# A change to a kernel

A Trainium2 kernel in Tile. Each change is traced through the code before it is run; then its result is given, and at the end why.

## The inputs

From the reference program:

~~~python
D_MODEL = 1024
BATCH = 1
SEQ = 512
DEPTH = 1
PLE_DIM = 256
BRANCH_WIDTH = 512
N_BRANCH = 3
SSM_WIDTH = BRANCH_WIDTH
SSM_GROUP = 16
SSM_GROUPS = SSM_WIDTH // SSM_GROUP
SSM_STATE = 64
DT_MIN = 1e-3
DT_MAX = 1e-1
CONV_WIDTH = BRANCH_WIDTH
CONV_TAPS = 3
HEAD_DIM = 64
N_Q_HEADS = BRANCH_WIDTH // HEAD_DIM
N_KV_HEADS = 2
GQA_GROUP = N_Q_HEADS // N_KV_HEADS
ATTN_WIDTH = N_Q_HEADS * HEAD_DIM
KV_WIDTH = N_KV_HEADS * HEAD_DIM
WINDOW = 128
BLOCK = WINDOW
ATTN_SCALE = 1.0 / math.sqrt(HEAD_DIM)
REL_BUCKETS = 32
REL_MAX_DIST = 128
FFN_HIDDEN = -(-8 * D_MODEL // (3 * 256)) * 256
RMS_EPS = 1e-6
IN_SIZES = (SSM_WIDTH, CONV_WIDTH, CONV_WIDTH, CONV_WIDTH, ATTN_WIDTH, KV_WIDTH, KV_WIDTH, N_BRANCH * D_MODEL)
IN_WIDTH = SSM_WIDTH + 3 * CONV_WIDTH + ATTN_WIDTH + 2 * KV_WIDTH + N_BRANCH * D_MODEL
kernel_name = "hybrid_s5_shortconv_swa_gated_trunk"
~~~

The reference program's inputs, by name, type and shape:

~~~text
x: float32 [1, 512, 1024]
p: float32 [1, 1, 512, 256]
rel_bias: float32 [32, 8]
norm_mix: float32 [1, 1024]
w_in: float32 [1, 1024, 5888]
ssm_lambda_re: float32 [1, 32, 64]
ssm_lambda_im: float32 [1, 32, 64]
ssm_b_re: float32 [1, 32, 64, 16]
ssm_b_im: float32 [1, 32, 64, 16]
ssm_c_re: float32 [1, 32, 16, 64]
ssm_c_im: float32 [1, 32, 16, 64]
ssm_d: float32 [1, 512]
ssm_log_dt: float32 [1, 32]
ssm_w_glu: float32 [1, 512, 512]
conv_w: float32 [1, 3, 512]
attn_sinks: float32 [1, 8]
w_branch: float32 [1, 3, 512, 1024]
w_out: float32 [1, 1024, 1024]
norm_ffn: float32 [1, 1024]
w_ffn_in: float32 [1, 1024, 5632]
w_ffn_out: float32 [1, 2816, 1024]
norm_ple: float32 [1, 1024]
w_ple_gate: float32 [1, 1024, 1024]
w_ple_proj: float32 [1, 256, 1024]
norm_final: float32 [1024]
~~~

## The kernel

This version passes the check below. Parts that the changes do not touch are left out, as marked.

~~~python
import math
from collections import deque
from contextlib import ExitStack
import concourse.bass as bass
import concourse.tile as tile
from concourse import mybir
from concourse._compat import with_exitstack
F32 = mybir.dt.float32
F32R = mybir.dt.float32r
I32 = mybir.dt.int32
AF = mybir.ActivationFunctionType
ALU = mybir.AluOpType
PSUM = bass.MemoryType.PSUM
DRAM = bass.MemoryType.DRAM
T = 512
D = 1024
KD = D // 128
FFN = 2816
EPS = 1e-6
NEG = -1.0e30
MAGIC = 12582912.0
TWO_PI_DN = 6.28318500518798828125
# ... lines 23 to 26 left out
C_ID = 0
C_OH = 128
C_CI = 512
C_CM = 576
C_KI = 640
C_SG = 649
C_SP = 650
C_HP = 651
C_NH = 652
C_N = 656
def _const_table():
# ... lines 38 to 49 left out
        else:
            c[32, C_OH + e] = NEG
    c[:, C_CI:C_CI + 64] = np.arange(64, dtype=np.float32)
    c[:, C_CM:C_CM + 64] = 1.0
    c[:, C_CM] = 0.0
    c[:, C_KI:C_KI + 9] = 8.0 - np.arange(9, dtype=np.float32)
    c[:64, C_SG] = -1.0
    c[64:, C_SG] = 1.0
    c[:, C_SP] = c[:, C_SG] * np.float32(TWO_PI_DN)
    c[:, C_HP] = np.float32(math.pi / 2)
    c[:, C_NH] = -0.5
    return c
@with_exitstack
def hybrid_trunk_kernel(
    ctx: ExitStack,
    tc: tile.TileContext,
    x, p, rel_bias, norm_mix, w_in, lam_re, lam_im, b_re, b_im, c_re, c_im, ssm_d, log_dt,
    w_glu, conv_w, sinks, w_branch, w_out, norm_ffn, w_ffn_in, w_ffn_out, norm_ple,
    w_ple_gate, w_ple_proj, norm_final, cst_in, out,
):
    nc = tc.nc
    pe, act, dve, pool, sp = nc.tensor, nc.scalar, nc.vector, nc.gpsimd, nc.sync
    x2 = x[0]
    out2 = out[0]
    ctx.enter_context(tc.manual_schedule(engines={mybir.EngineType.PE}))
    def open_pool(stack, name, bufs=1, **kw):
        return stack.enter_context(tc.tile_pool(name=name, bufs=bufs, **kw))
    const = open_pool(ctx, "const")
    gainp = open_pool(ctx, "gain")
    rawp = open_pool(ctx, "raw", 2)
    hla = open_pool(ctx, "hla", 4)
    hpool = open_pool(ctx, "hT")
    sm = open_pool(ctx, "sm", 4)
    dram = open_pool(ctx, "dram", space=DRAM)
    psz = open_pool(ctx, "psz", 5, space=PSUM)
    pst = open_pool(ctx, "pst", 3, space=PSUM)
    def ps_z():
        return psz.tile([128, 512], F32, tag="z", name="z")
    def ps_t():
        return pst.tile([128, 512], F32, tag="t", name="t")
    cst = const.tile([128, C_N], F32, tag="cst", name="cst")
    ident = cst[:, C_ID:C_ID + 128]
    def ccol(i, n=1):
        return cst[:, i:i + n]
    halves = []
    slabs = []
    def add_slab(ap, k, n, axis):
        s = len(slabs)
        slabs.append(dict(ap=ap, k=k, n=n, raw=None))
        cnt = 2 if k * n == 2048 else 1
        for i in range(cnt):
            halves.append(dict(s=s, i=i, cnt=cnt, axis=axis, hl=None))
    def kn(ap):
        return ap.rearrange("(k p) n -> p k n", p=128)
    W_IN = w_in[0]
    add_slab(kn(w_ple_proj[0]), 2, 1024, "n")
    Z_ORDER = [0, 2, 20, 16, 18, 8, 12, 4, 10, 14, 6]
    for c in Z_ORDER:
        add_slab(kn(W_IN[:, c * 128:c * 128 + 256]), 8, 256, "n")
    def add_gate(r, pair):
        c0 = 2816 + r * 1024 + pair * 256
        add_slab(kn(W_IN[:, c0:c0 + 256]), 8, 256, "n")
    def add_branch(r, pair):
        add_slab(kn(w_branch[0, r][:, pair * 256:pair * 256 + 256]), 4, 256, "n")
# ... lines 114 to 118 left out
    add_slab(kn(w_glu[0]), 4, 512, "n")
    add_gate(0, 1)
    add_branch(0, 0)
    add_branch(0, 1)
    for pair in (2, 3):
        add_gate(0, pair)
        add_branch(0, pair)
    for n in range(2):
        for kk in range(2):
            add_slab(kn(w_out[0][kk * 512:kk * 512 + 512, n * 512:n * 512 + 512]), 4, 512, "k")
    CHUNKS = [(0, 8), (8, 8), (16, 6)]
    for h0, hn in CHUNKS:
        for j in range(h0, h0 + hn, 2):
            for ab in range(2):
                c0 = ab * FFN + j * 128
                add_slab(kn(w_ffn_in[0][:, c0:c0 + 256]), 8, 256, "n")
        for n in range(2):
            for k0 in range(0, hn, 4):
                kq = min(4, hn - k0)
                r0 = (h0 + k0) * 128
                add_slab(kn(w_ffn_out[0][r0:r0 + kq * 128, n * 512:n * 512 + 512]), kq, 512, "k")
    for n in range(2):
        for kk in range(2):
            add_slab(kn(w_ple_gate[0][kk * 512:kk * 512 + 512, n * 512:n * 512 + 512]), 4, 512, "k")
    state = dict(split=0, load=0, next=0, slot=0, pools=[hla] * 4)
    def emit_load():
        s = slabs[state["load"]]
        state["load"] += 1
        t = rawp.tile([128, 2048], F32, tag="raw", name="raw")
        v = t[:, 0:s["k"] * s["n"]].rearrange("p (k n) -> p k n", k=s["k"])
        sp.dma_start(out=v, in_=s["ap"])
        s["raw"] = v
    def emit_split():
        h = halves[state["split"]]
        state["split"] += 1
        while state["load"] <= h["s"]:
            emit_load()
        s = slabs[h["s"]]
        k, n, i = s["k"], s["n"], h["i"]
        if h["cnt"] == 1:
            src = s["raw"]
        elif h["axis"] == "n":
            n //= 2
            src = s["raw"][:, :, i * n:(i + 1) * n]
        else:
            k //= 2
            src = s["raw"][:, i * k:(i + 1) * k, :]
        pl = state["pools"][state["slot"] % len(state["pools"])]
        state["slot"] += 1
        hi = pl.tile([128, 1024], F32R, tag="hi", name="hi").rearrange("p (k n) -> p k n", k=k)
        lo = pl.tile([128, 1024], F32R, tag="lo", name="lo").rearrange("p (k n) -> p k n", k=k)
        act.copy(out=hi, in_=src)
        dve.tensor_tensor(lo, src, hi.bitcast(F32), ALU.subtract)
        h["hl"] = (hi, lo)
        nxt = h["s"] + 2
        while state["load"] < min(nxt, len(slabs)):
            emit_load()
    def ensure(h):
        while state["split"] <= min(h, len(halves) - 1):
            emit_split()
    LOOK = [3]
    def take():
        h = state["next"]
        state["next"] += 1
        ensure(h + LOOK[0])
        return halves[h]["hl"]
    def split_ap(src, hi, lo):
        act.copy(out=hi, in_=src)
        dve.tensor_tensor(lo, src, hi.bitcast(F32), ALU.subtract)
    def mm3(ps, wh, wl, ah, al, first, last):
        pe.matmul(ps, wh, ah, start=first, stop=False)
        pe.matmul(ps, wh, al, start=False, stop=False)
        pe.matmul(ps, wl, ah, start=False, stop=last)
    peq = deque()
    def pump():
        if peq:
            peq.popleft()()
        if len(peq) > 6:
            peq.popleft()()
    def flush():
        while peq:
            peq.popleft()()
    def gemm_T(ps, hl, m0, ah, al, kn_, t0=0, t1=T):
        hi, lo = hl
        for k in range(kn_):
            mm3(ps[:, t0:t1], hi[:, k, m0:m0 + 128], lo[:, k, m0:m0 + 128],
                ah[:, k, t0:t1], al[:, k, t0:t1], k == 0, k == kn_ - 1)
            pump()
    bg = []
    def step():
        flush()
        for g in list(bg):
            try:
                next(g)
            except StopIteration:
                bg.remove(g)
    def drain():
        while bg or peq:
            step()
    def rstd_of(xt, junk):
        ss = sm.tile([128, 1], F32, tag="ss", name="ss")
        act.activation(out=junk, in_=xt, func=AF.Square, accum_out=ss)
        ms = sm.tile([128, 1], F32, tag="ms", name="ms")
        dve.tensor_scalar(ms, ss, 1.0 / D, EPS, ALU.mult, ALU.add)
        rs = sm.tile([128, 1], F32, tag="rs", name="rs")
        pool.tensor_tensor(rs, ms, ccol(C_NH), ALU.pow)
        return rs
    def norm_pre(np_, xt, gain):
        xn = np_.tile([128, D], F32, tag="xn", name="xn")
        rs = rstd_of(xt, xn)
        dve.scalar_tensor_tensor(xn, xt, rs, gain, ALU.mult, ALU.mult)
        return xn
    def norm_post(xn, dh, dl, t):
        for b in range(2):
            pt = ps_t()
            for k in range(4):
                pe.transpose(pt[:, k * 128:(k + 1) * 128], xn[:, (4 * b + k) * 128:(4 * b + k + 1) * 128], ident)
            v = pt.rearrange("p (k t) -> p k t", k=4)
            split_ap(v, dh[:, 4 * b:4 * b + 4, t * 128:(t + 1) * 128], dl[:, 4 * b:4 * b + 4, t * 128:(t + 1) * 128])
    def load_gain(v):
        g = gainp.tile([128, D], F32, tag="g", name="g")
        sp.dma_start(out=g, in_=v.partition_broadcast(128))
        return g
    def h_tiles():
        a = hpool.tile([128, KD, T], F32R, tag="h", name="h")
        b = hpool.tile([128, KD, T], F32R, tag="l", name="l")
        return a, b
    pp_d = dram.tile([T, D], F32, tag="pp", name="pp")
    su_d = dram.tile([512, 512], F32, tag="su", name="su")
    sy_d = dram.tile([512, 512], F32, tag="sy", name="sy")
    tb_d = dram.tile([128, 4 * 1536], F32, tag="tb", name="tb")
    bi_d = dram.tile([8, 384], F32, tag="bi", name="bi")
    pre = const.tile([128, 32, 9], F32, tag="pre", name="pre")
    pim = const.tile([128, 32, 9], F32, tag="pim", name="pim")
    mag8 = const.tile([128, 32], F32, tag="mag8", name="mag8")
    sink_b = const.tile([128, 8], F32, tag="sinkb", name="sink_b")
    vecs = const.tile([128, 16], F32, tag="vecs", name="vecs")
    ph1 = ExitStack()
    yp = open_pool(ph1, "yhl", 2, reuse_waits="tile")
    def y_tiles():
        a = yp.tile([128, 4, T], F32R, tag="yh", name="yh")
        b = yp.tile([128, 4, T], F32R, tag="yl", name="yl")
        return a, b
    st = ExitStack()
    stp = open_pool(st, "st", 2)
    pt_all = stp.tile([128, 4, 256], F32, tag="pin", name="pin", bufs=1)
    sp.dma_start(out=ident, in_=cst_in[:, C_ID:C_ID + 128])
    sp.dma_start(out=pt_all, in_=p[0, 0].rearrange("(t p) n -> p t n", p=128))
    emit_load()
    xts = []
    for t in range(4):
        xt = stp.tile([128, D], F32, tag="x", name="xt", bufs=3)
        sp.dma_start(out=xt, in_=x2[t * 128:(t + 1) * 128, :])
        xts.append(xt)
        if t == 0:
            sp.dma_start(out=cst[:, 128:C_N], in_=cst_in[:, 128:C_N])
            gain = load_gain(norm_mix[0])
    hTh, hTl = h_tiles()
    pTh = stp.tile([128, 2, T], F32R, tag="pth", name="pth", bufs=1)
    pTl = stp.tile([128, 2, T], F32R, tag="ptl", name="ptl", bufs=1)
    for k in range(2):
        pt = ps_t()
        for t in range(4):
            pe.transpose(pt[:, t * 128:(t + 1) * 128], pt_all[:, t, k * 128:(k + 1) * 128], ident)
        split_ap(pt, pTh[:, k], pTl[:, k])
    ensure(1)
    hl0, hl1 = halves[0]["hl"], halves[1]["hl"]
    state["next"] = 2
    xns = []
    def pp_tile(t):
        xns.append(norm_pre(stp, xts[t], gain))
        po = stp.tile([128, D], F32, tag="po", name="po")
        for n, (wh, wl) in enumerate((hl0, hl1)):
            ps = ps_z()
            for k in range(2):
                a, b = pTh[:, k, t * 128:(t + 1) * 128], pTl[:, k, t * 128:(t + 1) * 128]
                pe.matmul(ps, a, wh[:, k], start=(k == 0), stop=False)
                pe.matmul(ps, a, wl[:, k], start=False, stop=False)
                pe.matmul(ps, b, wh[:, k], start=False, stop=(k == 1))
            if n == 0:
                act.copy(out=po[:, 0:512], in_=ps)
            else:
                dve.tensor_copy(po[:, 512:1024], ps)
        sp.dma_start(out=pp_d[t * 128:(t + 1) * 128, :], in_=po)
    def post0(t):
        norm_post(xns[t], hTh, hTl, t)
    pp_tile(0)
    pp_tile(1)
    ensure(3)
    pp_tile(2)
    post0(0)
    pp_tile(3)
    post0(1)
    ensure(5)
    def exp_small(tp, o, xin, shp):
        xc = tp.tile(shp, F32, tag="e_xc", name="e_xc")
        tt = tp.tile(shp, F32, tag="e_tt", name="e_tt")
        nn = tp.tile(shp, F32, tag="e_n", name="e_n")
        r = tp.tile(shp, F32, tag="e_r", name="e_r")
        q = tp.tile(shp, F32, tag="e_q", name="e_q")
        sh = tp.tile(shp, I32, tag="e_sh", name="e_sh")
        m = MAGIC + 127.0
        dve.tensor_scalar(xc, xin, -87.0, 88.0, ALU.max, ALU.min)
        dve.tensor_scalar(tt, xc, 1.4426950408889634, m, ALU.mult, ALU.add)
        dve.tensor_scalar(nn, tt, -m, None, ALU.add)
        dve.tensor_scalar(sh, tt.bitcast(I32), 23, None, ALU.logical_shift_left)
        dve.scalar_tensor_tensor(r, nn, -0.693359375, xc, ALU.mult, ALU.add)
        dve.scalar_tensor_tensor(r, nn, 2.12194440e-4, r, ALU.mult, ALU.add)
        dve.tensor_scalar(q, r, 1.0 / 5040.0, 1.0 / 720.0, ALU.mult, ALU.add)
        dve.tensor_tensor(q, q, r, ALU.mult)
        for c in (1.0 / 120.0, 1.0 / 24.0, 1.0 / 6.0, 0.5, 1.0):
            dve.scalar_tensor_tensor(q, q, c, r, ALU.add, ALU.mult)
        dve.scalar_tensor_tensor(o, q, 1.0, sh.bitcast(F32), ALU.add, ALU.mult)
    def turns(t, n):
        dve.tensor_scalar(n, t, MAGIC, -MAGIC, ALU.add, ALU.add)
        dve.tensor_tensor(t, t, n, ALU.subtract)
        dve.scalar_tensor_tensor(n, t, -1.0, t, ALU.mult, ALU.max)
    def prep_gen(tp):
        vr = tp.tile([16, 128], F32, tag="vr", name="vr")
        act.dma_start(out=vr[0:4], in_=ssm_d[0].rearrange("(a b) -> a b", b=128))
        act.dma_start(out=vr[4:16], in_=conv_w[0].rearrange("k (a b) -> (k a) b", b=128))
        rb = tp.tile([64, 8], F32, tag="rb", name="rb")
# ... lines 341 to 343 left out
        lam = tp.tile([32, 2, 2, 64], F32, tag="lam", name="lam")
# ... lines 345 to 347 left out
        ldt = tp.tile([128, 32], F32, tag="ldt", name="ldt")
        act.dma_start(out=ldt, in_=log_dt[0].partition_broadcast(128))
        bt = tp.tile([32, 2, 1024], F32, tag="bt", name="bt")
        act.dma_start(out=bt[:, 0, :], in_=b_re[0].rearrange("g n p -> g (n p)"))
        act.dma_start(out=bt[:, 1, :], in_=b_im[0].rearrange("g n p -> g (n p)"))
        ctt = tp.tile([128, 4, 2, 64], F32, tag="ctt", name="ctt")
        act.dma_start(out=ctt[:, :, 0, :], in_=c_re[0].rearrange("(a g) p n -> (g p) a n", a=4))
        act.dma_start(out=ctt[:, :, 1, :], in_=c_im[0].rearrange("(a g) p n -> (g p) a n", a=4))
        yield
        ps = ps_t()
        pe.transpose(ps[:, 0:16], vr, ident[0:16, 0:16])
# ... lines 359 to 361 left out
        bo = tp.tile([8, 384], F32, tag="bo", name="bo")
# ... lines 363 to 367 left out
        lt = tp.tile([128, 2, 32], F32, tag="lt", name="lt")
# ... lines 369 to 374 left out
        T1 = tp.tile(S3, F32, tag="T1", name="T1")
        T2 = tp.tile(S3, F32, tag="T2", name="T2")
# ... lines 377 to 380 left out
        tabs = tp.tile([128, 4, 512], F32, tag="tabs", name="tabs")
# ... lines 382 to 387 left out
        act.mul(out=tabs[64:128, 3], in_=ps[0:64], mul=-1.0)
        yield
        LR, LI = lt[:, 0], lt[:, 1]
        S = [128, 32]
        def small(n):
            return tp.tile(S, F32, tag=n, name=n)
# ... lines 394 to 403 left out
        dve.scalar_tensor_tensor(f1, n1, -PI_C3, f1, ALU.mult, ALU.add)
        dve.tensor_scalar(f1, f1, INV_2PI, 0.5, ALU.mult, ALU.min)
        dve.tensor_scalar(f1, f1, -0.5, None, ALU.max)
        yield
        S9 = [128, 32, 9]
        tk = tp.tile(S9, F32, tag="tk", name="tk")
        nk = tp.tile(S9, F32, tag="nk", name="nk")
        mg = tp.tile(S9, F32, tag="mg", name="mg")
# ... lines 412 to 427 left out
        dve.tensor_tensor(f8, f8, n8, ALU.subtract)
        yield
        SC = [128, 32, 64]
        th = tp.tile(SC, F32, tag="bt", name="th")
        nh = tp.tile(SC, F32, tag="nh", name="nh")
        dve.tensor_tensor(th, f8.unsqueeze(2).to_broadcast(SC), ccol(C_CI, 64).unsqueeze(1).to_broadcast(SC), ALU.mult)
        turns(th, nh)
        for tg, off, kw in ((th, 1024, dict(scale=ccol(C_SP))), (nh, 512, dict(scale=-TWO_PI_DN, bias=ccol(C_HP)))):
            for ct in range(4):
                v = tg[:, ct * 8:ct * 8 + 8].rearrange("p g c -> p (g c)")
                act.activation(out=v, in_=v, func=AF.Sin, **kw)
            sp.dma_start(out=tb_d.rearrange("p (a n) -> p a n", a=4)[:, :, off:off + 512],
                         in_=tg.rearrange("p (a g) c -> p a (g c)", a=4))
        yield
        den, nr, cr, ci, t1 = small("den"), small("nr"), small("cr"), small("ci"), small("t1")
        a_re, a_im = pre[:, :, 7], pim[:, :, 7]
# ... lines 444 to 458 left out
        dve.tensor_scalar(sci, ci, ccol(C_SG), None, ALU.mult)
        yield
        m1 = tp.tile(S3, F32, tag="m1", name="m1")
        def bc(a):
            return a.unsqueeze(2).to_broadcast(S3)
        bb = tabs[:, 0].rearrange("p (g q) -> p g q", q=16)
        bs = tabs[:, 1].rearrange("p (g q) -> p g q", q=16)
        dve.tensor_tensor(bb, T1, bc(cr), ALU.mult)
        dve.tensor_tensor(m1, T2, bc(sci), ALU.mult)
        dve.tensor_tensor(bb, bb, m1, ALU.add)
        m2 = tp.tile(S3, F32, tag="m1", name="m1")
        dve.tensor_tensor(bs, T2, bc(scr), ALU.mult)
        dve.tensor_tensor(m2, T1, bc(ci), ALU.mult)
        dve.tensor_tensor(bs, bs, m2, ALU.subtract)
        yield
        for ct in range(4):
            sp.dma_start(out=tb_d[:, ct * 1536:ct * 1536 + 512].rearrange("p (a n) -> p a n", a=4),
                         in_=tabs[:, :, ct * 128:(ct + 1) * 128])
        yield
    pr = ExitStack()
    prp = open_pool(pr, "prep", side="right")
    bg.append(prep_gen(prp))
    step()
    def z_tile():
        hl = take()
        ps = ps_z()
        gemm_T(ps, hl, 0, hTh, hTl, KD)
        return ps
    def u_out(n, ps):
        uP = prp.tile([128, 8, 64], F32, tag="uP", name="uP", bufs=2)
        act.copy(out=uP, in_=ps.rearrange("p (c j) -> p j c", j=8))
        sp.dma_start(out=su_d[n * 128:(n + 1) * 128, :], in_=uP.rearrange("p j c -> p (j c)"))
    hu = [take(), take(), take()]
    pu = [ps_z() for _ in range(3)]
    gemm_T(pu[0], hu[0], 0, hTh, hTl, KD, 0, 256)
    post0(2)
    gemm_T(pu[1], hu[1], 0, hTh, hTl, KD, 0, 256)
    post0(3)
    step()
    gemm_T(pu[2], hu[2], 0, hTh, hTl, KD, 0, 256)
    st.close()
    for n in range(3):
        gemm_T(pu[n], hu[n], 0, hTh, hTl, KD, 256, 512)
        u_out(n, pu[n])
    step()
    u_out(3, z_tile())
    step()
    at = ExitStack()
    ap_ = open_pool(at, "attn")
    KH = [ap_.tile([128, T], F32R, tag=f"KH{v}", name="KH") for v in range(2)]
    KL = [ap_.tile([128, T], F32R, tag=f"KL{v}", name="KL") for v in range(2)]
    ps = z_tile()
    for v in range(2):
        src = ps[64 * v:64 * v + 64]
        for o in (0, 64):
            act.copy(out=KH[v][o:o + 64], in_=src)
            dve.tensor_tensor(KL[v][o:o + 64], src, KH[v][o:o + 64].bitcast(F32), ALU.subtract)
    step()
    ps = z_tile()
    vT = ap_.tile([128, T], F32, tag="vT", name="vT")
    act.copy(out=vT, in_=ps)
    bias = ap_.tile([128, 8, 256], F32, tag="bias", name="bias")
    bsrc = bi_d[:, :]
    sp.dma_start(out=bias, in_=bass.AP(tensor=bsrc.tensor, offset=bsrc.offset, ap=[[1, 128], [384, 8], [1, 256]]))
    vh = ap_.tile([128, 4, 128], F32R, tag="vh", name="vh")
    vl = ap_.tile([128, 4, 128], F32R, tag="vl", name="vl")
    step()
    Q = []
    for c in range(4):
# ... lines 528 to 533 left out
        for o in range(2):
            q = ap_.tile([128, T], F32R, tag=f"Q{2 * c + o}", name="Q")
# ... lines 536 to 538 left out
            dve.scalar_tensor_tensor(q[64 - 64 * o:128 - 64 * o], src, 0.125, hi.bitcast(F32), ALU.mult, ALU.subtract)
            Q.append(q)
        step()
    drain()
# ... lines 543 to 549 left out
    def qk_parts(u):
        kv, blk = u.kv, u.blk
        ks, kw, k0 = u.ks, u.kw, blk * 128 - (128 - u.ks)
        u.s = sfp.tile([128, 4, 256], F32, tag="s", name="s_t", bufs=4)
        u.mx = sm.tile([128, 4], F32, tag="mx", name="mx")
        def pair(pr_):
# ... lines 556 to 567 left out
            if pr_ == 0:
                return
            nm = sm.tile([128, 4], F32, tag="nm", name="nm")
            dve.tensor_scalar(nm, u.mx, -1.0, None, ALU.mult)
            dn = sm.tile([128, 4], F32, tag="dn", name="dn")
            sx = sm.tile([128, 4], F32, tag="sx", name="sx")
# ... lines 574 to 580 left out
            for h in range(4):
                dve.tensor_scalar(u.s[:, h, ks:256], u.s[:, h, ks:256], dn[:, h:h + 1], None, ALU.mult)
        return [lambda: pair(0), lambda: pair(1)]
    def tr_parts(u):
        u.PT = []
        def one(half):
            pt = ps_t()
            for h in range(4):
                pe.transpose(pt[:, h * 128:(h + 1) * 128], u.s[:, h, half * 128:(half + 1) * 128], ident)
            Ph = sfp.tile([128, 512], F32R, tag=f"Ph{half}", name="Ph")
            Pl = sfp.tile([128, 512], F32R, tag=f"Pl{half}", name="Pl")
            split_ap(pt, Ph, Pl)
            u.PT.append((u.blk - 1 + half, Ph, Pl))
        return [lambda h=h: one(h) for h in range(u.ks // 128, 2)]
    def pv_parts(u):
        def go():
            kv, blk = u.kv, u.blk
            po = ps_t()
            for i, (kb, Ph, Pl) in enumerate(u.PT):
                wv = vh[:, kb, 64 * kv:64 * kv + 64]
                wl = vl[:, kb, 64 * kv:64 * kv + 64]
                mm3(po[0:64], wv, wl, Ph, Pl, i == 0, i == len(u.PT) - 1)
            pv = po[0:64].rearrange("p (a b t) -> p b a t", a=2, b=2)
            for o in range(2):
                dh = yah[64 * o:64 * o + 64, 2 * kv:2 * kv + 2, blk * 128:(blk + 1) * 128]
                dl = yal[64 * o:64 * o + 64, 2 * kv:2 * kv + 2, blk * 128:(blk + 1) * 128]
                split_ap(pv[:, o], dh, dl)
        return [go]
    units = []
    for blk in range(4):
        for kv in range(2):
            u = Unit()
            u.kv, u.blk, u.ks = kv, blk, (0 if blk else 128)
            u.kw = 256 - u.ks
            units.append(u)
    def attn_gen():
        n = len(units)
        for i in range(n + 4):
            if 0 <= i - 4:
                peq.extend(pv_parts(units[i - 4]))
            if 0 <= i - 3 < n:
                peq.extend(tr_parts(units[i - 3]))
            if i < n:
                peq.extend(qk_parts(units[i]))
            yield
    bg.append(attn_gen())
    step()
    for pair in range(2):
        cc, acc = [], []
        for i in range(2):
            ps = z_tile()
            c = cvp.tile([128, T], F32, tag="cc", name="cc", bufs=2)
            act.copy(out=c, in_=ps)
            cc.append(c)
            step()
        for i in range(2):
            ch = 2 * pair + i
            ps = z_tile()
            v = cvp.tile([128, T + 2], F32, tag="v", name="v")
            dve.memset(v[:, 0:2], 0.0)
            dve.tensor_tensor(v[:, 2:T + 2], ps, cc[i], ALU.mult)
            a = cvp.tile([128, T], F32, tag="acc", name="acc", bufs=2)
            def tap(k):
                return vecs[:, 4 + 4 * k + ch:5 + 4 * k + ch]
            dve.tensor_scalar(a, v[:, 0:T], tap(0), None, ALU.mult)
            dve.scalar_tensor_tensor(a, v[:, 1:T + 1], tap(1), a, ALU.mult, ALU.add)
            dve.scalar_tensor_tensor(a, v[:, 2:T + 2], tap(2), a, ALU.mult, ALU.add)
            acc.append(a)
            step()
        for i in range(2):
# ... lines 651 to 659 left out
    merged = mp.tile([128, KD, T], F32, tag="merged", name="merged")
# ... lines 661 to 663 left out
    dbuf = sp_.tile([128, 8, 8, 16], F32, tag="D", name="dbuf", bufs=1)
    pool.memset(dbuf, 0.0)
    ybox = []
    SE = [128, 8, 8, 16]
    SC = [128, 8, 64]
    def ssm_gen(ct):
        rows = slice(ct * 128, (ct + 1) * 128)
        g0 = ct * 8
        tb = sp_.tile([128, 512], F32, tag="tb", name="tb")
        sp.dma_start(out=tb, in_=tb_d[:, ct * 1536:ct * 1536 + 512])
        uu = sp_.tile(SC, F32, tag="uu", name="uu")
# ... lines 675 to 677 left out
        def t3(i):
            return tb[:, i * 128:(i + 1) * 128].rearrange("p (g q) -> p g q", q=16)
        def t4(i):
            return t3(i).unsqueeze(2).to_broadcast(SE)
        def p4(tab, m0):
            return tab[:, g0:g0 + 8, m0:m0 + 8].unsqueeze(3).to_broadcast(SE)
        yield
        E = sp_.tile(SE, F32, tag="EW", name="E", bufs=3)
        tmp = sp_.tile(SE, F32, tag="ewt", name="ewt", bufs=1)
        dve.tensor_tensor(E, t4(0), p4(pre, 1), ALU.mult)
        pool.tensor_tensor(tmp, t4(1), p4(pim, 1), ALU.mult)
        dve.tensor_tensor(E, E, tmp, ALU.add)
        yield
        kps = ps_t()
        ET = sp_.tile([128, 8, 128], F32, tag="ET", name="ET", bufs=1)
        def k_one(g):
            pe.matmul(kps[:, g * 16:(g + 1) * 16], E[:, g].rearrange("p m q -> p (m q)"), t3(2)[:, g],
                      start=True, stop=True)
            if g == 7:
                ko = sp_.tile([128, 128], F32, tag="ko", name="ko")
                act.copy(out=ko, in_=kps[:, 0:128])
                for i in range(8):
                    sp.dma_start(out=dbuf[0:128 - 16 * i, i].rearrange("p g q -> p (g q)"), in_=ko[16 * i:128])
        def e_tr(b):
            pt = ps_t()
            for g in range(4):
                pe.transpose(pt[:, g * 128:(g + 1) * 128], E[:, 4 * b + g].rearrange("p m q -> p (m q)"), ident)
            act.copy(out=ET[:, 4 * b:4 * b + 4].rearrange("p g n -> p (g n)"), in_=pt)
        for b in range(2):
            peq.append(lambda b=b: e_tr(b))
        for g in range(0, 8, 2):
            peq.append(lambda g=g: (k_one(g), k_one(g + 1)))
        W = sp_.tile(SE, F32, tag="EW", name="W", bufs=3)
        tmp = sp_.tile(SE, F32, tag="ewt", name="ewt", bufs=1)
# ... lines 712 to 714 left out
        mt = sp_.tile(SC, F32, tag="mt", name="mt", bufs=1)
        dve.tensor_tensor(mt, mag8[:, g0:g0 + 8].unsqueeze(2).to_broadcast(SC),
                          ccol(C_CM, 64).unsqueeze(1).to_broadcast(SC), ALU.mult)
        cs = sp_.tile([128, 2, 512], F32, tag="cs", name="cs", bufs=1)
        sp.dma_start(out=cs, in_=tb_d[:, ct * 1536 + 512:(ct + 1) * 1536].rearrange("p (a n) -> p a n", a=2))
        cosT = cs[:, 0].rearrange("p (g c) -> p g c", g=8)
        sinT = cs[:, 1].rearrange("p (g c) -> p g c", g=8)
        yield
        vps = ps_t()
        v3 = vps.rearrange("p (g c) -> p g c", g=8)
        box = {}
        def v_one(g):
            pe.matmul(vps[:, g * 64:(g + 1) * 64], ET[:, g], uu[:, g], start=True, stop=True)
            if g < 7:
                return
            vsw = sp_.tile(SC, F32, tag="sa", name="vsw")
            act.copy(out=vsw[0:64], in_=v3[64:128])
            act.copy(out=vsw[64:128], in_=v3[0:64])
            G = sp_.tile(SC, F32, tag="sb", name="G")
# ... lines 734 to 736 left out
            R = sp_.tile(SC, F32, tag="sa", name="R")
            dve.tensor_tensor_scan(R.rearrange("p g c -> p (g c)"), mt.rearrange("p g c -> p (g c)"),
                                   G.rearrange("p g c -> p (g c)"), 0.0, ALU.mult, ALU.add)
            gsw = sp_.tile(SC, F32, tag="sc", name="gsw")
            act.copy(out=gsw[0:64], in_=R[64:128])
            act.copy(out=gsw[64:128], in_=R[0:64])
            sv = sp_.tile(SC, F32, tag="sb", name="sv")
# ... lines 744 to 748 left out
        for g in range(0, 8, 2):
            peq.append(lambda g=g: (v_one(g), v_one(g + 1)))
        yield
        Dg = sp_.tile(SE, F32, tag="EW", name="Dg", bufs=3)
        act.copy(out=Dg, in_=dbuf.rearrange("p i g q -> p g i q"))
        yield
        yield
        yps = ps_t()
        def y_one(g):
            o = yps[:, g * 64:(g + 1) * 64]
            pe.matmul(o, W[:, g].rearrange("p i q -> p (i q)"), box["sv"][:, g], start=True, stop=False)
            pe.matmul(o, Dg[:, g].rearrange("p i q -> p (i q)"), uu[:, g], start=False, stop=True)
            if g < 7:
                return
            ys = sp_.tile(SC, F32, tag="ya", name="ys", bufs=1)
            act.copy(out=ys, in_=yps.rearrange("p (g c) -> p g c", g=8))
            for i in range(8):
                sp.dma_start(out=sy_d[rows, i * 64:(i + 1) * 64].rearrange("(g q) c -> q g c", q=16),
                             in_=ys[16 * i:16 * i + 16])
            un = sp_.tile(SC, F32, tag="un", name="un", bufs=1)
            sp.dma_start(out=un, in_=su_d[rows, :].rearrange("p (j c) -> p j c", j=8))
            yr = sp_.tile(SC, F32, tag="yb", name="yr", bufs=1)
            sp.dma_start(out=yr, in_=sy_d[rows, :].rearrange("p (i c) -> p i c", i=8))
            box["un"], box["yr"] = un, yr
        for g in range(8):
            peq.append(lambda g=g: y_one(g))
        yield
        yield
        yield
        un, yr = box["un"], box["yr"]
        yc = sp_.tile(SC, F32, tag="ya", name="yc", bufs=1)
        dve.scalar_tensor_tensor(yc, un[:, ::-1, :], vecs[:, ct:ct + 1], yr, ALU.mult, ALU.add)
        qq = sp_.tile(SC, F32, tag="un", name="qq", bufs=1)
        pool.tensor_tensor(qq, yc, yc, ALU.mult)
        dve.tensor_scalar(qq, qq, 0.044715, 1.0, ALU.mult, ALU.add)
        dve.tensor_tensor(qq, qq, yc, ALU.mult)
        act.activation(out=qq, in_=qq, func=AF.Sigmoid, scale=1.5957691216057308)
        yu = sp_.tile([128, T], F32, tag="yb", name="yu", bufs=1)
        dve.tensor_tensor(yu.rearrange("p (c i) -> p i c", i=8)[:, ::-1, :], yc, qq, ALU.mult)
        if not ybox:
            ybox.append(y_tiles())
        split_ap(yu, ybox[0][0][:, ct], ybox[0][1][:, ct])
        yield
    slot_n = [0]
    SSM_SLOTS = {0: 0, 4: 1, 8: 2, 12: 3}
    def slot():
        if slot_n[0] in SSM_SLOTS:
            bg.append(ssm_gen(SSM_SLOTS[slot_n[0]]))
        slot_n[0] += 1
        step()
    def gates():
        r = []
        for i in range(2):
            ps = z_tile()
            sg = sgp[0].tile([128, T], F32, tag="sg", name="sg", bufs=sgp[1])
            act.activation(out=sg, in_=ps, func=AF.Sigmoid)
            r.append(sg)
            slot()
        return r
    def branch(d0, sgs, yh, yl, mode, mh=None, ml=None):
        hl = take()
        for i in range(2):
            d = d0 + i
            ps = ps_z()
            gemm_T(ps, hl, i * 128, yh, yl, 4)
            if mode == 0:
                dve.tensor_tensor(merged[:, d], ps, sgs[i], ALU.mult)
                continue
            dve.tensor_tensor(sgs[i], ps, sgs[i], ALU.mult)
            dve.tensor_tensor(merged[:, d], merged[:, d], sgs[i], ALU.add)
            if mode == 2:
                split_ap(merged[:, d], mh[:, d], ml[:, d])
        slot()
    slot()
    for d0 in range(0, 8, 2):
        branch(d0, gates(), ych, ycl, 0)
    for d0 in range(0, 8, 2):
        branch(d0, gates(), yah, yal, 1)
    sg0 = gates()
    drain()
    ysh, ysl = ybox[0]
    yfh, yfl = y_tiles()
    h_glu = [take(), take()]
    for m in range(4):
        ps = ps_z()
        gemm_T(ps, h_glu[m // 2], (m % 2) * 128, ysh, ysl, 4)
        sg = sp_.tile([128, T], F32, tag="sa", name="gs")
        act.activation(out=sg, in_=ps, func=AF.Sigmoid)
        yv = sp_.tile([128, T], F32, tag="sc", name="yv")
        dve.tensor_tensor(yv, ysh[:, m].bitcast(F32), ysl[:, m].bitcast(F32), ALU.add)
        dve.tensor_tensor(yv, yv, sg, ALU.mult)
        split_ap(yv, yfh[:, m], yfl[:, m])
    sst.close()
    sgp[0], sgp[1] = mp, 4
    mst = ExitStack()
    mhp = open_pool(mst, "mhl", side="right")
    mh = mhp.tile([128, KD, T], F32R, tag="mh", name="mh")
    ml = mhp.tile([128, KD, T], F32R, tag="ml", name="ml")
    sg1 = gates()
    branch(0, sg0, yfh, yfl, 2, mh, ml)
    branch(2, sg1, yfh, yfl, 2, mh, ml)
    for d0 in (4, 6):
        branch(d0, gates(), yfh, yfl, 2, mh, ml)
    mg_st.close()
    ph1.close()
    xp = open_pool(ctx, "xres")
    hlb = open_pool(ctx, "hlb", 3)
    state["pools"] = [hla] * 4 + [hlb] * 3
    state["slot"] = 3
    xr = xp.tile([128, 4, D], F32, tag="xr", name="xr")
    sp.dma_start(out=xr, in_=x2.rearrange("(t p) d -> p t d", p=128))
    wk = open_pool(ctx, "work", 2)
    gain = load_gain(norm_ffn[0])
    def accum(t, n, ps):
        dst = xr[:, t, n * 512:(n + 1) * 512]
        dve.tensor_tensor(dst, ps, dst, ALU.add)
    def td_mm(ps, ah, al, kk, ts, hi, lo, k, last, ns=slice(0, 512)):
        pe.matmul(ps, ah[:, kk, ts], hi[:, k, ns], start=(kk == 0), stop=False)
        pe.matmul(ps, ah[:, kk, ts], lo[:, k, ns], start=False, stop=False)
        pe.matmul(ps, al[:, kk, ts], hi[:, k, ns], start=False, stop=last)
    def td_outer_k(ah, al, kn_, n):
        pss = [ps_z() for _ in range(4)]
        for h in range(kn_ // 2):
            hi, lo = take()
            for t in range(4):
                for k in range(2):
                    kk = 2 * h + k
                    td_mm(pss[t], ah, al, kk, slice(t * 128, (t + 1) * 128), hi, lo, k, kk == kn_ - 1)
        for t in range(4):
            accum(t, n, pss[t])
    def td_gemm(ah, al, kn_, pre_fn=None, post_fn=None):
        td_outer_k(ah, al, kn_, 0)
        if pre_fn is None:
            td_outer_k(ah, al, kn_, 1)
            return
        h0 = state["next"]
        nh = kn_ // 2
        state["next"] += nh
        for t in range(4):
            ensure(h0 + nh - 1 + t)
            ps = ps_z()
            for kk in range(kn_):
                hi, lo = halves[h0 + kk // 2]["hl"]
                td_mm(ps, ah, al, kk, slice(t * 128, (t + 1) * 128), hi, lo, kk % 2, kk == kn_ - 1)
                if kk == 2 and t >= 2:
                    post_fn(t - 2)
            accum(t, 1, ps)
            pre_fn(t)
    class Norm:
        def __init__(self, gain):
            self.gain, self.xn, self.h = gain, {}, None
        def pre(self, t):
            self.xn[t] = norm_pre(wk, xr[:, t], self.gain)
        def post(self, t):
            if self.h is None:
                self.h = h_tiles()
            norm_post(self.xn[t], self.h[0], self.h[1], t)
    nf = Norm(gain)
    td_gemm(mh, ml, 8, nf.pre, nf.post)
    mst.close()
    fst = ExitStack()
    fp = open_pool(fst, "ffn")
    gain = load_gain(norm_ple[0])
    npl = Norm(gain)
    for ci, (h0, hn) in enumerate(CHUNKS):
        gh = fp.tile([128, 8, T], F32R, tag="gh", name="gh")
        gl = fp.tile([128, 8, T], F32R, tag="gl", name="gl")
        for j in range(0, hn, 2):
            sil = []
            first = ci == 0 and j == 0
            if first:
                hTh, hTl = nf.h
                hls, pf = [], []
                for i in range(4):
                    hls.append(take())
                    ps = ps_z()
                    pf.append(ps)
                    gemm_T(ps, hls[i], 0, hTh, hTl, KD, 0, 256)
                    if i in (0, 2):
                        nf.post(2 + i // 2)
            for i in range(2):
                if first:
                    ps = pf[i]
                    gemm_T(ps, hls[i], 0, hTh, hTl, KD, 256, 512)
                else:
                    ps = z_tile()
                s = fp.tile([128, T], F32, tag="sil", name="sil", bufs=3)
                act.activation(out=s, in_=ps, func=AF.Silu)
                sil.append(s)
            for i in range(2):
                if first:
                    ps = pf[2 + i]
                    gemm_T(ps, hls[2 + i], 0, hTh, hTl, KD, 256, 512)
                else:
                    ps = z_tile()
                dve.tensor_tensor(sil[i], ps, sil[i], ALU.mult)
                split_ap(sil[i], gh[:, j + i], gl[:, j + i])
        if ci == 2:
            td_gemm(gh, gl, hn, npl.pre, npl.post)
        else:
            td_gemm(gh, gl, hn)
    fst.close()
    ep = open_pool(ctx, "ple")
    gain = load_gain(norm_final)
    ppt = ep.tile([128, 4, D], F32, tag="ppt", name="ppt")
    sp.dma_start(out=ppt, in_=pp_d.rearrange("(t p) d -> p t d", p=128))
    xg = ep.tile([128, 4, D], F32, tag="xg", name="xg")
    ssq = ep.tile([128, 4, 4], F32, tag="ssq", name="ssq")
    ah, al = npl.h
    def finish(t, ps, c0, w, si):
        cs = slice(c0, c0 + w)
        sg = ep.tile([128, 512], F32, tag="pg", name="pg", bufs=3)
        act.activation(out=sg[:, 0:w], in_=ps, func=AF.Sigmoid)
        dve.tensor_tensor(sg[:, 0:w], sg[:, 0:w], ppt[:, t, cs], ALU.mult)
        dve.tensor_tensor(xr[:, t, cs], xr[:, t, cs], sg[:, 0:w], ALU.add)
        act.activation(out=sg[:, 0:w], in_=xr[:, t, cs], func=AF.Square, accum_out=ssq[:, t, si:si + 1])
        dve.tensor_tensor(xg[:, t, cs], xr[:, t, cs], gain[:, cs], ALU.mult)
    for n in range(2):
        h0 = state["next"]
        state["next"] += 4
        for t in range(4):
            ensure(h0 + 3 + t)
            ts = slice(t * 128, (t + 1) * 128)
            pieces = [(0, 512)] if n == 0 or t < 3 else [(0, 256), (256, 256)]
            for pi, (c0, w) in enumerate(pieces):
                ps = ps_z()
                for kk in range(8):
                    hi, lo = halves[h0 + kk // 2]["hl"]
                    td_mm(ps[:, 0:w], ah, al, kk, ts, hi, lo, kk % 2, kk == 7, slice(c0, c0 + w))
                    if n == 0 and t < 2 and kk == 3:
                        npl.post(2 + t)
                finish(t, ps[:, 0:w], n * 512 + c0, w, n + pi)
            if n == 0:
                continue
            ss = sm.tile([128, 1], F32, tag="ss", name="ss")
            dve.tensor_tensor(ss, ssq[:, t, 0:1], ssq[:, t, 1:2], ALU.add)
            if len(pieces) == 2:
                dve.tensor_tensor(ss, ss, ssq[:, t, 2:3], ALU.add)
            ms = sm.tile([128, 1], F32, tag="ms", name="ms")
            dve.tensor_scalar(ms, ss, 1.0 / D, EPS, ALU.mult, ALU.add)
            rs = sm.tile([128, 1], F32, tag="rs", name="rs")
            pool.tensor_tensor(rs, ms, ccol(C_NH), ALU.pow)
            for hf in range(2):
                cs = slice(hf * 512, hf * 512 + 512)
                if hf == 0:
                    act.activation(out=xg[:, t, cs], in_=xg[:, t, cs], func=AF.Copy, scale=rs)
                else:
                    dve.tensor_scalar(xg[:, t, cs], xg[:, t, cs], rs, None, ALU.mult)
                sp.dma_start(out=out2[t * 128:(t + 1) * 128, cs], in_=xg[:, t, cs])
_INS = ['x', 'p', 'rel_bias', 'norm_mix', 'w_in', 'ssm_lambda_re', 'ssm_lambda_im', 'ssm_b_re', 'ssm_b_im',
        'ssm_c_re', 'ssm_c_im', 'ssm_d', 'ssm_log_dt', 'ssm_w_glu', 'conv_w', 'attn_sinks', 'w_branch', 'w_out',
        'norm_ffn', 'w_ffn_in', 'w_ffn_out', 'norm_ple', 'w_ple_gate', 'w_ple_proj', 'norm_final']
_OUTS = [((1, 512, 1024), 'float32')]
def kernel(**inputs):
    import numpy as _np
    import concourse.bacc as _bacc
    import concourse.tile as _tile
    from concourse import mybir as _mybir
    from concourse.bass_utils import run_bass_kernel_spmd as _run
    nc = _bacc.Bacc("TRN2", target_bir_lowering=False, num_devices=1)
    arrays, args = {}, []
    named = [(n, inputs[n]) for n in _INS] + [("shape_consts", _const_table())]
    for name, a in named:
        a = _np.ascontiguousarray(a)
        arrays[f"in_{name}_dram"] = a
        args.append(nc.dram_tensor(f"in_{name}_dram", a.shape, _mybir.dt.from_np(a.dtype), kind="ExternalInput").ap())
    for i, (shape, dtype) in enumerate(_OUTS):
        dt = _mybir.dt.from_np(_np.dtype(dtype))
        args.append(nc.dram_tensor(f"out_{i}_dram", shape, dt, kind="ExternalOutput").ap())
    with _tile.TileContext(nc) as tc:
        hybrid_trunk_kernel(tc, *args)
    r = _run(nc, [arrays], core_ids=[0])
    got = tuple(r.results[0][f"out_{i}_dram"] for i in range(len(_OUTS)))
    return got[0]
~~~

## The check

Each version is built for the chip and then run in the instruction-level simulator with its race detector on. The run must end, and the outputs must be finite and agree with the reference within bounds. A version can fail by a data race, a semaphore race, a deadlock, NaN or inf, wrong values, a read of memory that it has not written, or a refusal by the build. The simulator fills memory that was never written with NaN and refuses most reads of bytes that still belong to an earlier tile. Tile gives a tile its slot at its first write; tiles of one tag take their slots in the order in which the code first writes them, while other ready work may be reordered; a deadlock over slots is found when the kernel is built.

## Change 1, to the kernel above

~~~diff
--- before.py
+++ after.py
@@ -71,7 +71,7 @@
     pe, act, dve, pool, sp = nc.tensor, nc.scalar, nc.vector, nc.gpsimd, nc.sync
     x2 = x[0]
     out2 = out[0]
-    ctx.enter_context(tc.manual_schedule(engines={mybir.EngineType.PE}))
+    ctx.enter_context(tc.manual_schedule())
     def open_pool(stack, name, bufs=1, **kw):
         return stack.enter_context(tc.tile_pool(name=name, bufs=bufs, **kw))
     const = open_pool(ctx, "const")
~~~

### Trace

1. The diff has one hunk. `tc.manual_schedule(engines={mybir.EngineType.PE})` becomes `tc.manual_schedule()`. The engine set is dropped, so the call no longer limits code order to PE. No tile, tag, `bufs`, bank, shape or index is altered. Affected are the queues of ACT, DVE, Pool and SP. The natural reading is that they now keep the order in which the code traces them, as PE did before. The builder's default is not printed, so that reading is an assumption.

2. Under that reading, a deadlock can come from two things together: an instruction that waits for a slot held by a later reader, and that reader depending on an instruction behind the waiter in the same queue. The places where code writes a new tile before the old one's last reader are taken in order.

3. Does `xt` with `bufs=3` close a cycle? The load of `xts[3]` sits on SP and needs the slot of `xts[0]`, read by `norm_pre` in `pp_tile(0)`. That needs `xts[0]`, `gain` and `cst`. All were issued on SP before it, the latter two under `if t == 0`. The splits of halves 0 and 1 need slab 0, whose `emit_load()` is also earlier. SP resumes.

4. Does `xn` with two slots close one? `pp_tile(2)` starts with `act.activation(out=junk...)` into xn2, which needs xn0's slot. xn0's last readers are the PE transposes of `post0(0)`, later in code.
   - PE must first pass the matmuls of `pp_tile(2)`, z tiles 4 and 5. Tile 5 takes the slot of z tile 0, copied out by ACT in `pp_tile(0)`, ahead of the blocked Square.
   - The transposes use t tiles 2 and 3. Tile 3 needs t tile 0, emptied before `pp_tile(0)`.

   xn0 is therefore released. For xn3, `post0(1)` uses t tiles 4 and 5; tile 5 needs t tile 2, emptied by the splits of `post0(0)`, which precede Square(xn3). This also resolves.

5. Weight halves: `hla` has 4 slots for each of `hi` and `lo`, and `state["pools"]` is `[hla] * 4`, one pool. Slab 0 has k*n = 2048, so it gives halves 0 and 1. Slab 1 gives 2 and 3, slab 2 gives 4 and 5, slab 3 gives 6 and 7. `ensure(1)` and `ensure(3)` fill the four slots with 0 to 3. `ensure(5)`, after `pp_tile(3)`, splits 4 and 5 into the slots of 0 and 1, whose last readers are the `pp_tile(3)` matmuls already traced. At this point halves 2, 3, 4 and 5 are live.

6. Next comes `hu = [take(), take(), take()]` with `next` = 2 and `LOOK` = 3.
   - First take: h = 2, `ensure(5)`, nothing to do.
   - Second take: h = 3, `ensure(6)`. `emit_split` traces `act.copy(out=hi, in_=src)` for half 6.
   - Third take: h = 4, `ensure(7)`, half 7.

   Who frees a `hi` slot for half 6? Half 2 is read by `gemm_T(pu[0], hu[0], ..., 0, 256)` and again by `gemm_T(pu[n], hu[n], 0, hTh, hTl, KD, 256, 512)` with n = 0. Half 3 ends at n = 1, half 4 at n = 2, half 5 at `u_out(3, z_tile())`. Every one needs the second range or lies after it on PE.

7. Columns 256 to 512 of `hTh` are written by `post0(2)` and `post0(3)`. These go through `norm_post` to `split_ap`, whose `act.copy(out=hi...)` is an ACT instruction. Both are traced after `hu`, so they stand behind half 6's copy on ACT. The circle:
   - ACT's copy for half 6 waits for the release of half 2;
   - that release waits for the PE matmuls over 256:512;
   - these wait for ACT's copies in `post0(2)` and `post0(3)`;
   - these wait behind half 6's copy on ACT.

   Before the change ACT was free to take the `post0` copies first, being ready work, so the circle stayed open. The Trainium skill (PSUM page) states that the ScalarE queue is strict FIFO, so nothing at run time can pull them forward either.

8. Could a free slot rescue it? Slots 0 and 1 already went to halves 4 and 5, and `hlb` is added only after `ph1.close()`. No line before the loop ends a reader of halves 2 to 5. The omitted lines of `prep_gen` touch no `hla` tile in what is printed and cannot move ACT's order.

9. Other places: operands, space and data dependencies are unaltered, so nothing suggests a race, an unwritten read or a changed value. Later look-ahead splits could block similarly but come after.

10. Weighing: the circle of step 7 depends on no timing. It is expected to be met first, most likely when the build finds no slot for half 6. The remaining doubt is the meaning of the call without `engines`. Forecast: a deadlock.

Verdict before the run: it deadlocks (chance of passing: 6 in 100).

### Result

The version deadlocked.

~~~text
DeadlockException: Deadlock detected!
Tile t_401 (needed by I-402, InstMatmult from kernel.py::235) is waiting for a slot of tag 't' (without tag= or offset=, a tile's tag is its name) of pool 'pst' (bufs=3); all of that tag's slots are held by t_356, t_363, t_394.
Tile hi_319 (needed by I-321, InstTensorCopy from kernel.py::170) is waiting for a slot of tag 'hi' (without tag= or offset=, a tile's tag is its name) of pool 'hla' (bufs=4); all of that tag's slots are held by hi_196, hi_202, hi_286, hi_292.
If the tiles on a line above must be live at the same time, raise bufs= for their tag or give some of them another tag.
  line 1018, in kernel: with _tile.TileContext(nc) as tc:
~~~

## Trying a fix

Steps 6 and 7 found it: `hi_319` is half 6; `hi_196`, `hi_202`, `hi_286`, `hi_292` are halves 2 to 5; `t_401` waits behind the blocked `post0` copies. Likely the same slip: `ssm_gen(0)` splits into a third `yh` at slot 9, before the `ych` readers of slots 10 to 12.

~~~diff
--- before.py
+++ after.py
@@ -489,5 +489,7 @@
         act.copy(out=uP, in_=ps.rearrange("p (c j) -> p j c", j=8))
         sp.dma_start(out=su_d[n * 128:(n + 1) * 128, :], in_=uP.rearrange("p j c -> p (j c)"))
+    LOOK[0] = 1
     hu = [take(), take(), take()]
+    LOOK[0] = 3
     pu = [ps_z() for _ in range(3)]
     gemm_T(pu[0], hu[0], 0, hTh, hTl, KD, 0, 256)
@@ -791,5 +793,5 @@
         yield
     slot_n = [0]
-    SSM_SLOTS = {0: 0, 4: 1, 8: 2, 12: 3}
+    SSM_SLOTS = {3: 0, 7: 1, 11: 2, 15: 3}
     def slot():
         if slot_n[0] in SSM_SLOTS:
~~~

With `LOOK[0] = 1` the takes reach `ensure(5)`, so half 6 is split after the 256:512 matmuls. Starting the generators three slots later puts the first `ybox` write at slot 12, behind the last `ych` matmuls, and the last one at slot 24 of 26, before `drain()`. The `EW` tiles keep their phase. Remaining risks are pool closures and order in left-out lines, such as where `sg0` lives. A pass is more likely than not. Chance of passing: 73 in 100.

The patched version passed the check.

The run confirms that the two hunks together clear the deadlock; the patched version was not run on a chip. The `LOOK[0]` lines cure the reported circle and give up splitting halves 6 and 7 before `post0(2)`. The `SSM_SLOTS` hunk was not tested alone: it rests on a guess that left-out lines give both `yh` slots to `ych` and `yah`, and it starts each `ssm_gen` three slots later. All engines stay in code order.

## Why change 1 failed

The rule comes from the message: the next tile of a tag waits while all slots of the tag are held. On a queue kept in code order, its first write also holds back everything traced behind it, so at least one holder must have readers that need none of that, directly or through another queue. In the kernel that passed first, only PE was held to code order, so ACT could do the `post0` copies before the split of half 6.

On a chip. The build stops while the instructions are being ordered, so no program exists and nothing reaches a chip.

The trace in hindsight. The forecast was right, and step 6 with step 7 decided it. Recounted, these hold: halves 2 to 5 live, `ensure(6)` at the second take, z tile 5 on the slot of z tile 0, t tile 5 on that of t tile 2.

Step 7 left out a nearer link: the three `pst` slots run out too, so PE stops at a transpose of `post0(3)` before the 256:512 matmuls that the step names.

Step 1 rested on a guess about the builder's default; the deadlock naming an ACT copy supports it. Step 8 touched on left-out `prep_gen` lines, and the message lists no `hi` holder from them. The later look-ahead splits of step 9 do not deadlock in the patched version, which keeps `LOOK` at 3 after `hu`. Whether the `ybox` write would have deadlocked at its old slot was not run.

To carry over. When a change fixes further engines to code order, list at each first write of a tile, a look-ahead split for one, the live tiles of its tag. Where they fill all the slots, check that at least one of them can be released without an instruction traced later on the queue that would block.
